# A change to a kernel

A Trainium2 kernel in raw Bass. Each change is traced through the code before it is run; then its result is given, and at the end why.

## The inputs

From the reference program:

~~~python
D_MODEL = 1024
BATCH = 1
SEQ = 256
DEPTH = 2
N_MIXERS = 2
N_CONV_LAYERS = (DEPTH + 1) // 2
N_ATTN_LAYERS = DEPTH // 2
D_FF = 2816
CONV_WIDTH = 31
DIFF_HEAD_DIM = 64
N_DIFF_HEADS = D_MODEL // (2 * DIFF_HEAD_DIM)
Q_BLOCK = 128
EPS = 1e-6
kernel_name = "hybrid_conformer_conv_diff_attn_macaron"
_drawn_inputs = setup_inputs
def setup_inputs(seed: int = 0) -> dict:
    key = jax.random.key(seed)
    ks = jax.random.split(key, 24)
    D, F, W, H, d = D_MODEL, D_FF, CONV_WIDTH, N_DIFF_HEADS, DIFF_HEAD_DIM
    NC, NA = N_CONV_LAYERS, N_ATTN_LAYERS
    nrm = lambda k, shape, s: jax.random.normal(k, shape, jnp.float32) * s
    gain = lambda k, shape: 1.0 + nrm(k, shape, 0.02)
    return {
        "x": nrm(ks[0], (BATCH, SEQ, D), 1.0),
        "ffn_norm": gain(ks[1], (DEPTH, 2, D)),
        "ffn_w_in": nrm(ks[2], (DEPTH, 2, D, 2 * F), D ** -0.5),
        "ffn_w_out": nrm(ks[3], (DEPTH, 2, F, D), F ** -0.5),
        "mix_norm": gain(ks[4], (DEPTH, D)),
        "conv_w_in": nrm(ks[5], (NC, D, 2 * D), D ** -0.5),
        "conv_b_in": nrm(ks[6], (NC, 2 * D), 0.02),
        "conv_dw": nrm(ks[7], (NC, W, D), W ** -0.5),
        "conv_dw_b": nrm(ks[8], (NC, D), 0.02),
        "conv_ln_g": gain(ks[9], (NC, D)),
        "conv_ln_b": nrm(ks[10], (NC, D), 0.02),
        "conv_w_out": nrm(ks[11], (NC, D, D), D ** -0.5),
        "conv_b_out": nrm(ks[12], (NC, D), 0.02),
        "attn_w_qkv": nrm(ks[13], (NA, D, 3 * D), D ** -0.5),
        "attn_q_norm": gain(ks[14], (NA, d)),
        "attn_k_norm": gain(ks[15], (NA, d)),
        "attn_lq1": nrm(ks[16], (NA, d), 0.1),
        "attn_lk1": nrm(ks[17], (NA, d), 0.1),
        "attn_lq2": nrm(ks[18], (NA, d), 0.1),
        "attn_lk2": nrm(ks[19], (NA, d), 0.1),
        "attn_subln_g": gain(ks[20], (NA, 2 * d)),
        "attn_w_out": nrm(ks[21], (NA, D, D), D ** -0.5),
    }
def setup_inputs(seed=0):
    import zlib
    import numpy as np
    out = dict(_drawn_inputs(seed))
    spreads = {}
    factors = {'ffn_norm': 3.373,
     'mix_norm': 2.917,
     'conv_b_in': 3.73,
     'conv_ln_g': 3.484,
     'conv_ln_b': 3.742,
     'attn_q_norm': 7.459,
     'attn_k_norm': 7.827,
     'attn_subln_g': 6.488}
    for name, (base, spread) in spreads.items():
        noise = np.random.default_rng([zlib.crc32(name.encode()), seed]).standard_normal(out[name].shape)
        drawn = base * np.exp(spread * noise) if base else spread * noise
        out[name] = __import__('jax').numpy.asarray(drawn.astype(out[name].dtype))
    for name, factor in factors.items():
        out[name] = (out[name] * factor).astype(out[name].dtype)
    return out
~~~

## The kernel

This version passes the check below. Parts that the changes do not touch are left out, as marked.

~~~python
import math
from contextlib import ExitStack
import numpy as np
import concourse.bass as bass
from concourse import mybir
ALU = mybir.AluOpType
ACT = mybir.ActivationFunctionType
F32 = mybir.dt.float32
F32R = mybir.dt.float32r
AX_X = mybir.AxisListType.X
P = 128
D = 1024
T = 256
TT = T // P
KT = D // P
F = 2816
W = 31
PAD = W - 1
# ... lines 19 to 25 left out
CH = 256
FCH = F // CH
BANK = 512
UNIT = 2048
HALF = UNIT // 2
# ... lines 31 to 43 stand in the diff
UNIT0, CHUNK0, OUT0, FFN0 = [], [], [], []
_u = _c = _o = _f = 0
# ... lines 46 to 55 left out
CONV, ATTN = 1, 4
# ... lines 57 to 59 left out
POWER_AT = {key: n for n, key in enumerate(POWERS)}
GROUP = 4
# ... lines 62 to 70 stand in the diff
        def sem(name):
            return ctx.enter_context(nc.semaphore(name))
# ... lines 73 to 76 left out
        xg = sb("xg", [P, TT, D])
# ... lines 78 to 80 left out
        h_hi = sb("h_hi", [P, 2, 2, T], F32R)
        h_lo = sb("h_lo", [P, 2, 2, T], F32R)
# ... lines 83 to 85 left out
        ident = consts[:, 0:P]
        dist = consts[:, P:3 * P]
        ss = sb("ss", [P, 6, TT, 2])
# ... lines 89 to 95 stand in the diff
        pg = ctx.enter_context(nc.psum_tensor("pg", [P, 2, BANK], F32))
        pt = ctx.enter_context(nc.psum_tensor("pt", [P, 2, BANK], F32))
        at = 0
        ab = mix[:, at:at + TT * BANK].rearrange("p (t n) -> p t n", t=TT)
        at += TT * BANK
# ... lines 101 to 131 stand in the diff
        qT = mix[:, at:at + H * T].rearrange("p (h n) -> p h n", h=H)
        at += H * T
# ... lines 134 to 137 left out
        sc = mix[:, at:at + 2 * 2 * T].rearrange("p (s c n) -> p s c n", s=2, c=2)
        at += 2 * 2 * T
# ... lines 140 to 147 stand in the diff
        lam4 = small[:, 4:4 + 4 * DH].rearrange("p (a d) -> p a d", a=4)
        lsum = small[:, 260:262]
# ... lines 150 to 180 left out
        h_hi_done = sem("h_hi_done")
        h_lo_done = sem("h_lo_done")
# ... lines 183 to 196 stand in the diff
        sig_done = sem("sig_done")
        ab_done = sem("ab_done")
        u_turned = sem("u_turned")
        pad_zero = sem("pad_zero")
        u_placed = sem("u_placed")
        tap_done = sem("tap_done")
        c_turned = sem("c_turned")
        ln_b_set = sem("ln_b_set")
        ln_done = [sem(f"ln_done{t}") for t in range(TT)]
# ... lines 206 to 226 left out
        on_done = sem("on_done")
        on_turned = sem("on_turned")
# ... lines 229 to 244 stand in the diff
                return ffn_w_in[layer, which].rearrange("(k p) n -> p k n", p=P), F
            if kind == "conv":
                return conv_w_in[0].rearrange("(k p) n -> p k n", p=P), D
            return attn_w_qkv[0].rearrange("(k p) n -> p k n", p=P), None
        def w_out_source(s):
            kind, layer, which, _ = STAGES[s]
# ... lines 251 to 253 left out
        def _(sp):
# ... lines 255 to 257 left out
            def load_first(s, n, c, part, i=0):
                slot_free(n, i)
                src, apart = w_in_source(s)
                dst = raw[n % RAW][:].rearrange("p (k n) -> p k n", k=4)
                rows = slice(4 * part, 4 * part + 4)
                for g in range(2):
                    if apart is not None:
                        sp.dma_start(dst[:, :, g * CH:(g + 1) * CH],
                                     src[:, rows, bass.ds(c * CH + g * apart, CH)]).then_inc(raw_ready[n % RAW], 16)
                    else:
                        two = slice(4 * part + 2 * g, 4 * part + 2 * g + 2)
                        sp.dma_start(dst[:, 2 * g:2 * g + 2, :],
                                     src[:, two, bass.ds(QKV_CHUNKS[c] * BANK, BANK)]).then_inc(raw_ready[n % RAW], 16)
            def load_second(s, n, c, i=0):
                slot_free(n, i)
                src = w_out_source(s)
                dst = raw[n % RAW][:].rearrange("p (k n) -> p k n", k=2)
                for g in range(2):
                    sp.dma_start(dst[:, g:g + 1, :], src[:, bass.ds(c * 2 + g, 1), :]).then_inc(raw_ready[n % RAW], 16)
# ... lines 277 to 300 left out
            for half in range(2):
                for t in range(TT):
                    sp.wait_ge(x_ready, 4 * 5 + 2 * half + t + 1)
                    sp.dma_start(out[0, t * P:(t + 1) * P, half * BANK:(half + 1) * BANK],
                                 xs[:, t, half * BANK:(half + 1) * BANK]).then_inc(out_stored, 16)
            sp.wait_ge(out_stored, 16 * 4)
        @block.gpsimd
        def _(pool):
# ... lines 309 to 321 stand in the diff
                src, dst = {"turn": lambda: (msq[:, a, :], rstd[:, a, :]), "ln": lambda: (ln_v, ln_r),
                            "qk": lambda: (grp[:, t, :], grr[:, t, :]), "out": lambda: (grp[:, t, 0:GROUP], grr[:, t, 0:GROUP])}[kind]()
                if kind == "turn" and a == CONV:
                    for half in range(2):
                        pool.wait_ge(turned, 4 * CONV + 2 * half + 2)
# ... lines 327 to 329 left out
                pool.wait_ge(mean_done, n + 1)
                nc.gpsimd.tensor_tensor(dst, src, exponent[:, 0:src.shape[-1]], ALU.pow).then_inc(power_done, 1)
# ... lines 332 to 353 stand in the diff
                        for c in range(2):
                            for b, v in enumerate((attn_q_norm, attn_k_norm)):
                                pool.dma_start(gq[c * DH:(c + 1) * DH, b:b + 1],
                                               v[0].rearrange("(d a) -> d a", a=1)).then_inc(at_loaded, 16)
                        pool.dma_start(gs, attn_subln_g[0].rearrange("(d a) -> d a", a=1)).then_inc(at_loaded, 16)
# ... lines 359 to 361 left out
        def _(pe):
            def unit_ready(n, i=0):
                pe.wait_ge(lo_done, 2 * (n + 1) + i * 2 * RING)
            def products(dst, stat_hi, stat_lo, moves, first, last, begins, ends=None):
# ... lines 366 to 371 left out
                for j, (m_hi, _) in enumerate(moves):
                    mm = pe.matmul(dst[j], stat_lo, m_hi, start=False, stop=last)
                    if ends is not None:
                        mm.then_inc(ends, 1)
            def first_unit(n, part, banks, hooks={}, i=0, norm=None):
                if n:
                    unit_ready(n, i)
                else:
                    pe.wait_ge(lo_done, 1)
                hi, lo = w_hi[n % RING], w_lo[n % RING]
                pieces = [(k, t) for k in range(4) for t in range(TT)]
                if norm is not None:
                    pieces.sort(key=lambda piece: piece[1])
                for j, (k, t) in enumerate(pieces):
                    if j in hooks:
                        hooks[j]()
                    if norm is not None and k == 0:
                        pe.wait_ge(a_lo_done, 4 * norm + 2 * part + t + 1)
                    if n == 0 and j == 2:
                        unit_ready(n)
                    kt = 4 * part + k
                    cols = slice(k * BANK, (k + 1) * BANK)
                    tok = slice(t * P, (t + 1) * P)
                    end = kt == KT - 1
                    products([banks[t]], a_hi[:, kt, tok], a_lo[:, kt, tok], [(hi[:, cols], lo[:, cols])],
                             kt == 0, end, j == 0, chunk_done if end else None)
            def second_unit(s, n, left, first, last, hooks={}, i=0, by_tile=False):
                unit_ready(n, i)
                hi, lo = w_hi[n % RING], w_lo[n % RING]
                def part(k, t, halves, end, begins):
# ... lines 402 to 422 left out
            def turn(r, half, t):
                pe.wait_ge(xg_ready, 4 * r + 2 * half + t + 1)
                if half:
                    pe.wait_ge(a_lo_done, 4 * r + t + 1)
                for k in range(4):
# ... lines 428 to 442 stand in the diff
                banks0 = [acc[:, 2 * t, :] for t in range(TT)]
                def turn_hidden(c, i=0):
# ... lines 445 to 449 left out
                    mm.then_inc(hid_turned, 1)
                def hidden_ready(c, i=0):
# ... lines 452 to 458 stand in the diff
                    n = u + 2 + 3 * (c - 1)
                    first_unit(n, 0, banks, {4: lambda: turn_hidden(c - 1, 0)} if first else {}, i)
# ... lines 461 to 472 left out
            def conv(s):
                u, c0 = UNIT0[s], CHUNK0[s]
                chunks = STAGES[s][3]
# ... lines 476 to 482 stand in the diff
                                              hid[:, t, k * P:(k + 1) * P], ident)
                    mm.then_inc(u_turned, 1)
                for c in range(chunks):
                    banks = [(acc if c % 2 else pg)[:, t, :] for t in range(TT)]
                    if c >= 2:
                        pe.wait_ge(chunk_out, 2 * (c0 + c - 1))
                    if c == 0:
                        enter(s, banks)
# ... lines 491 to 533 stand in the diff
                    second_unit(s, u + 2 * chunks + w, a_left(w), w == 0, w == KT // 2 - 1)
            def attn(s):
# ... lines 536 to 644 left out
        def _(act):
# ... lines 646 to 652 left out
            def tick(n, i=0, mid=None):
                if n + AHEAD < UNITS:
                    round_half(n + AHEAD, 0, i)
                if mid is not None:
                    mid()
                if n + AHEAD < UNITS:
                    round_half(n + AHEAD, 1, i)
            def turn(r, half, t):
                act.wait_ge(turned, 4 * r + 2 * half + t + 1)
                nc.scalar.copy(a_hi[:, 4 * half:4 * half + 4, t * P:(t + 1) * P],
                               pt[:, t, :].rearrange("p (k n) -> p k n", k=4)).then_inc(a_hi_done, 1)
# ... lines 664 to 672 left out
            def enter(s):
                n = UNIT0[s] + AHEAD
                for half in range(2):
                    for t in range(TT):
                        turn(s, half, t)
                    for t in range(TT):
                        square(s, half, t)
                    round_half(n, half)
            def ffn(s):
                f, u, c0 = FFN0[s], UNIT0[s], CHUNK0[s]
                def gate(c, i=0):
                    for t in range(TT):
                        act.wait_ge(chunk_done, 2 * (c0 + c) + t + 1 + i * 4)
                        src = pg[:, t, 0:CH] if c else acc[:, 2 * t, 0:CH]
                        nc.scalar.activation(sil[:, t, :], src, ACT.Silu,
                                             scale=rstd[:, s, t:t + 1]).then_inc(silu_done, 1)
                def hidden(c, i=0):
                    act.wait_ge(hid_turned, FCH * f + c + 1 + i * 2)
                    nc.scalar.copy(h_hi[:, c % 2, :, :].rearrange("p k n -> p (k n)"), pt[:, 0, :]).then_inc(h_hi_done, 1)
# ... lines 692 to 707 left out
                if s:
                    tick(u + 1)
# ... lines 710 to 719 stand in the diff
                    n = u + 2 + 3 * (c - 1)
                    if not skip_first:
# ... lines 722 to 735 left out
            def conv(s):
                u, c0 = UNIT0[s], CHUNK0[s]
# ... lines 738 to 765 stand in the diff
                        tick(u + 2 * c, 0, lambda: place(c - 1))
# ... lines 767 to 788 stand in the diff
                tick(u + 2 * chunks)
                for w in range(1, 4):
                    tick(u + 2 * chunks + w)
            def attn(s):
                u, c0 = UNIT0[s], CHUNK0[s]
                def take(c):
                    for t in range(TT):
                        act.wait_ge(chunk_done, 2 * (c0 + c) + t + 1)
                        src = acc[:, 2 + t, :] if c % 2 else pg[:, t, :]
                        if c not in Q_OR_K:
                            nc.scalar.activation(vv[:, t, (c // 3) * BANK:(c // 3 + 1) * BANK], src, ACT.Copy,
                                                 scale=rstd[:, s, t:t + 1]).then_inc(qkv_out, 1)
                            continue
                        m = Q_OR_K.index(c)
                        if m and t == 0:
                            act.wait_ge(q_turned, TT * m)
                        nc.scalar.activation(xg[:, 0, t * BANK:(t + 1) * BANK], src, ACT.Copy,
                                             scale=rstd[:, s, t:t + 1])
                        nc.scalar.activation(xg[:, 1, t * BANK:(t + 1) * BANK], src, ACT.Square,
                                             scale=rstd[:, s, t:t + 1]).then_inc(qkv_out, 1)
                def place_q(m):
                    dst, a = (qT, 0) if m % 2 == 0 else (kT, 1)
                    if m == 0:
                        act.wait_ge(at_loaded, 16 * 9)
                    for t in range(TT):
                        act.wait_ge(q_turned, 2 * m + t + 1)
                        nc.scalar.activation(dst[:, GROUP * (m // 2):GROUP * (m // 2 + 1), t * P:(t + 1) * P],
                                             pt[:, t, :].rearrange("p (k n) -> p k n", k=4), ACT.Copy,
                                             scale=gq[:, a:a + 1]).then_inc(q_placed, 1)
                def set_bias(h):
                    if h >= 2:
                        act.wait_ge(mx_done, 2 * h - 2)
                    nc.scalar.activation(bias[:, h % 2, :], dist, ACT.Copy, scale=-2.0 ** (-8.0 * (h + 1) / H)).then_inc(bias_set, 1)
# ... lines 822 to 828 left out
                def place_p(n):
# ... lines 830 to 833 left out
                    nc.scalar.copy(aT[:, n % 2, :, :].rearrange("p b n -> p (b n)")[:, 0:keys],
                                   pt[:, 0, 0:keys]).then_inc(p_placed, 1)
# ... lines 836 to 929 left out
        def _(dve):
            links = [0]
            def link(ins):
                links[0] += 1
                ins.then_inc(step, 1)
                dve.wait_ge(step, links[0])
# ... lines 936 to 942 left out
            def tick(n, i=0, mid=None):
                if n + AHEAD < UNITS:
                    rest_half(n + AHEAD, 0, i)
                if mid is not None:
                    mid()
                if n + AHEAD < UNITS:
                    rest_half(n + AHEAD, 1, i)
# ... lines 950 to 972 left out
            def enter(s, scale):
                if s == 0:
                    for half in range(2):
                        for t in range(TT):
                            times_gain(s, half, t)
                    for t in range(TT):
                        turn_rest(s, 0, t)
                    for n in range(3):
                        rest_half(n, 0)
                        rest_half(n, 1)
                    for t in range(TT):
                        turn_rest(s, 1, t)
                    token_factors(s)
                    rest_half(3, 0)
                    rest_half(3, 1)
                    tick(UNIT0[s])
                    return
                n = UNIT0[s] + AHEAD
                for t in range(TT):
                    update(s, 0, t, scale)
                    times_gain(s, 0, t)
                for t in range(TT):
                    update(s, 1, t, scale)
                    turn_rest(s, 0, t)
                    times_gain(s, 1, t)
                rest_half(n, 0)
                for t in range(TT):
                    turn_rest(s, 1, t)
                token_factors(s)
                rest_half(n, 1)
            def ffn(s):
                f, u, c0 = FFN0[s], UNIT0[s], CHUNK0[s]
                def gated(c, i=0):
                    for t in range(TT):
                        dve.wait_ge(silu_done, 2 * (FCH * f + c) + t + 1 + i * 4)
                        src = pg[:, t, CH:2 * CH] if c else acc[:, 2 * t, CH:2 * CH]
                        nc.vector.scalar_tensor_tensor(out=hid[:, t, :], in0=src,
                                                       scalar=rstd[:, s, t:t + 1], in1=sil[:, t, :],
                                                       op0=ALU.mult, op1=ALU.mult).then_inc(chunk_out, 1)
                def hidden(c, i=0):
                    dve.wait_ge(h_hi_done, FCH * f + c + 1 + i * 2)
                    nc.vector.tensor_tensor(h_lo[:, c % 2, :, :].rearrange("p k n -> p (k n)"), pt[:, 0, :],
                                            h_hi[:, c % 2, :, :].rearrange("p k n -> p (k n)").bitcast(F32),
                                            ALU.subtract).then_inc(h_lo_done, 1)
                if s:
                    tick(u + 1)
# ... lines 1019 to 1026 stand in the diff
                    n = u + 2 + 3 * (c - 1)
                    if not skip_first:
# ... lines 1029 to 1042 left out
            def conv(s):
                u, c0 = UNIT0[s], CHUNK0[s]
                chunks = STAGES[s][3]
                def glu(c):
                    src = acc if c % 2 else pg
                    dve.wait_ge(bin_loaded[c * CH // BANK], 16)
                    for t in range(TT):
                        dve.wait_ge(chunk_done, 2 * (c0 + c) + t + 1)
                        nc.vector.scalar_tensor_tensor(
                            out=ab[:, t, :].rearrange("p (g n) -> p g n", g=2),
                            in0=src[:, t, :].rearrange("p (g n) -> p g n", g=2),
                            scalar=rstd[:, s, t:t + 1], in1=b_in[:, :, c * CH:(c + 1) * CH],
                            op0=ALU.mult, op1=ALU.add).then_inc(ab_done, 1)
# ... lines 1056 to 1120 stand in the diff
                    mm = nc.vector.tensor_tensor(xs[:, t, :], xs[:, t, :], b_out, ALU.add)
                link(mm)
                for w in range(1, 4):
                    tick(u + 2 * chunks + w)
            def attn(s):
# ... lines 1126 to 1136 left out
                def norm(scaled, t, n, power, done):
# ... lines 1138 to 1140 left out
                    nc.vector.tensor_tensor(groups(scaled, t, n), groups(scaled, t, n), factors, ALU.mult).then_inc(done, 1)
                def mean_squares(t, n, under):
                    g = grp[:, t, 0:BANK // n]
                    link(nc.vector.reduce_sum(g, groups(halves(1), t, n), AX_X))
                    nc.vector.tensor_scalar(g, g, under / n, under * EPS, ALU.mult, ALU.add).then_inc(mean_done, 1)
# ... lines 1146 to 1239 left out
            for s, (kind, _, _, _) in enumerate(STAGES):
                enter(s, 0.5 if s and STAGES[s - 1][0] == "ffn" else 1.0)
                {"ffn": ffn, "conv": conv, "attn": attn}[kind](s)
# ... lines 1243 to 1255 stand in the diff
        arrays[f"in_{name}"] = a
        args.append(nc.dram_tensor(f"in_{name}", a.shape, mybir.dt.from_np(a.dtype), kind="ExternalInput").ap())
    away = np.arange(P)[:, None] + P - np.arange(2 * P)[None, :]
# ... lines 1259 to 1264 stand in the diff
~~~

## The check

Each version is built for the chip and then run in the instruction-level simulator with its race detector on. The run must end, and the outputs must be finite and agree with the reference within bounds. A version can fail by a data race, a semaphore race, a deadlock, NaN or inf, wrong values, a read of memory that it has not written, or a refusal by the build. The simulator fills memory that was never written with NaN and refuses most reads of bytes that still belong to an earlier tile.

## Change 1, to the kernel above

~~~diff
--- before.py
+++ after.py
@@ -31,13 +31,16 @@
 RAW = 3
 RING = 6
 AHEAD = 4
-MIX = 7600
-VK = 4
-PK = KT - VK
-SLOTS = 3
-DIAGS = 2 * SLOTS
+MIX = 7552
+VK = 3
 ROWS = W + 3
-HEAD, STEP, TAIL = 3, 2 * SLOTS, 4
+PC = 64
+GROUPS = (D - VK * P) // PC
+SHIFTS = 16
+LAG = SHIFTS - 1
+HALVES = 2 * GROUPS
+HALF_COLS = SHIFTS * PC
+DIAG_RING = 4
 STAGES = [("ffn", 0, 0, FCH), ("conv", 0, 0, 2 * D // BANK), ("ffn", 0, 1, FCH),
           ("ffn", 1, 0, FCH), ("attn", 1, 0, 3 * D // BANK), ("ffn", 1, 1, FCH)]
 SECOND = {"ffn": FCH, "conv": KT // 2, "attn": KT // 2}
@@ -62,9 +65,11 @@
 QKV_CHUNKS = [0, 2, 4, 1, 3, 5]
 Q_OR_K = [0, 1, 3, 4]
 STEPS = H * TT
-def trunk(nc, x, ffn_norm, ffn_w_in, ffn_w_out, mix_norm, conv_w_in, conv_b_in, conv_dw, conv_dw_b,
-          conv_ln_g, conv_ln_b, conv_w_out, conv_b_out, attn_w_qkv, attn_q_norm, attn_k_norm,
-          attn_lq1, attn_lk1, attn_lq2, attn_lk2, attn_subln_g, attn_w_out, shape_consts, out):
+EARLY = 4
+TAPS_DONE = [VK * W - EARLY - 2, VK * W - EARLY - 1, VK * W]
+def trunk(nc, x, ffn_norm, ffn_w_in, ffn_w_out, mix_norm, conv_w_in, conv_b_in, conv_w_out, conv_b_out,
+          attn_w_qkv, attn_q_norm, attn_k_norm, attn_lq1, attn_lk1, attn_lq2, attn_lk2, attn_subln_g,
+          attn_w_out, shape_consts, conv_table, conv_diags, out):
     with ExitStack() as ctx:
         def sb(name, shape, dt=F32):
             return ctx.enter_context(nc.sbuf_tensor(name, shape, dt))
@@ -89,7 +94,7 @@
         rstd = sb("rstd", [P, 6, TT])
         msq = sb("msq", [P, 6, TT])
         exponent = sb("exponent", [P, 8])
-        more_diags = sb("more_diags", [P, 2, DIAGS - 3, P], F32R)
+        diags = sb("diags", [P, DIAG_RING, HALF_COLS])
         mix = sb("mix", [P, MIX])
         junk = mix[:, 0:2 * BANK].rearrange("p (t n) -> p t n", t=TT)
         acc = ctx.enter_context(nc.psum_tensor("acc", [P, 4, BANK], F32))
@@ -101,31 +106,26 @@
         sg = sil
         up = mix[:, at:at + VK * (PAD + T)].rearrange("p (k n) -> p k n", k=VK)
         at += VK * (PAD + T)
+        up2 = mix[:, at:at + GROUPS * (LAG + P)].rearrange("p (g n) -> p g n", g=GROUPS)
+        at += GROUPS * (LAG + P)
         cv = mix[:, at:at + KT * T].rearrange("p (k n) -> p k n", k=KT)
         at += KT * T
-        rows = cv[:].rearrange("p k n -> p (k n)")[0:ROWS, 0:D]
+        cv2 = cv[:, VK:KT, :].rearrange("p k (h n) -> p (k h) n", h=2)
+        table = mix[:, at:at + KT * ROWS + GROUPS]
         chan = mix[:, at:at + KT * ROWS].rearrange("p (k w) -> p k w", k=KT)
         at += KT * ROWS
-        tap_hi = mix[:, at:at + PK * W].rearrange("p (k w) -> p k w", k=PK).bitcast(F32R)
-        at += PK * W
-        tap_lo = mix[:, at:at + PK * W].rearrange("p (k w) -> p k w", k=PK)
-        at += PK * W
+        group_b = mix[:, at:at + GROUPS]
+        at += GROUPS
         b_out = mix[:, at:at + D]
         at += D
-        bn = mix[:, at:at + 24].rearrange("p (t a s) -> p t a s", t=TT, a=2)
-        at += 24
-        mv = mix[:, at:at + 4].rearrange("p (t a) -> p t a", t=TT)
+        bn = mix[:, at:at + 48].rearrange("p (t a s) -> p t a s", t=2, a=4)
+        at += 48
+        mv = mix[:, at:at + 4].rearrange("p (t a) -> p t a", t=2)
         at += 4
         ln_v, ln_r, ln_b = mix[:, at:at + 2], mix[:, at + 2:at + 4], mix[:, at + 4:at + 5]
         at += 5
         warm = mix[:, at:at + 1]
         at += 1
-        in_h = [h[:].rearrange("p a k n -> p (a k n)") for h in (h_hi, h_lo)]
-        up_hi, up_lo = (h[:, 0:2 * (PAD + T)].rearrange("p (k n) -> p k n", k=2) for h in in_h)
-        def diag(part, d):
-            slot, here = d % DIAGS, 3
-            first = 2 * (PAD + T) + slot * P
-            return in_h[part][:, first:first + P] if slot < here else more_diags[:, part, slot - here, :]
         assert at <= MIX
         b_in = xg
         at = 0
@@ -140,8 +140,8 @@
         aT = hs[:, 0, :, :].rearrange("p t (b n) -> p t b n", n=P)
         bias = hs[:, 1, :, :]
         o_sb = gain[:, 0, :].rearrange("p (t n) -> p t n", t=TT)
-        small = mix[:, at:at + 400]
-        at += 400
+        small = mix[:, at:at + 384]
+        at += 384
         assert at <= MIX
         gq = small[:, 0:2]
         gs = small[:, 2:3]
@@ -183,14 +183,9 @@
         acc_done = sem("acc_done")
         out_stored = sem("out_stored")
         step = sem("step")
-        rows_loaded = sem("rows_loaded")
-        rows_turned = sem("rows_turned")
-        chan_set = sem("chan_set")
-        tap_lo_set = sem("tap_lo_set")
+        table_loaded = sem("table_loaded")
         b_out_loaded = sem("b_out_loaded")
-        up_lo_set = sem("up_lo_set")
-        diag_hi_set = sem("diag_hi_set")
-        diag_lo_set = sem("diag_lo_set")
+        diag_loaded = [sem(f"diag_loaded{i}") for i in range(DIAG_RING)]
         diag_used = sem("diag_used")
         cv_taken = sem("cv_taken")
         bin_loaded = [sem("bin_loaded0"), sem("bin_loaded1")]
@@ -229,16 +224,10 @@
         o_hi_done = sem("o_hi_done")
         o_lo_done = sem("o_lo_done")
         block = ctx.enter_context(nc.Block())
-        def over_taps(engine, pair, do, after_head=None):
-            for j in range(HEAD):
-                do(pair * W + j, j, 0)
-            if after_head is not None:
-                after_head()
-            with engine.Fori(0, (W - HEAD - TAIL) // STEP) as i:
-                for j in range(HEAD, HEAD + STEP):
-                    do(pair * W + j, i * STEP + j, i)
-            for j in range(W - TAIL, W):
-                do(pair * W + j, j, 0)
+        def sums(g):
+            return acc[:, 2 + g % 2, 0:P]
+        def by_parity(j):
+            return (pg, pt)[j // 2][:, j % 2, :].rearrange("p (i n) -> p i n", i=2)
         def w_in_source(s):
             kind, layer, which, _ = STAGES[s]
             if kind == "ffn":
@@ -309,13 +298,16 @@
             gains = [ffn_norm[0, 0], mix_norm[0], ffn_norm[0, 1], ffn_norm[1, 0], mix_norm[1], ffn_norm[1, 1]]
             def load_gain(n):
                 pool.dma_start(gain[:, n % 2, :], gains[n].partition_broadcast(P)).then_inc(gain_loaded[n % 2], 16)
+            def load_diags(h):
+                if h >= DIAG_RING:
+                    pool.wait_ge(diag_used, h - DIAG_RING + 1)
+                pool.dma_start(diags[:, h % DIAG_RING, :], conv_diags[h]).then_inc(diag_loaded[h % DIAG_RING], 16)
             pool.wait_ge(x_loaded[TT - 1], 16)
             load_gain(1)
-            pool.dma_start(rows[0:W, :], conv_dw[0]).then_inc(rows_loaded, 16)
-            for a, v in enumerate((conv_dw_b, conv_ln_g, conv_ln_b)):
-                pool.dma_start(rows[W + a:W + a + 1, :], v).then_inc(rows_loaded, 16)
+            pool.dma_start(table, conv_table).then_inc(table_loaded, 16)
             pool.dma_start(b_out, conv_b_out[0].partition_broadcast(P)).then_inc(b_out_loaded, 16)
             nc.gpsimd.memset(up[:, :, 0:PAD], 0.0).then_inc(pad_zero, 1)
+            nc.gpsimd.memset(up2[:, :, 0:LAG], 0.0).then_inc(pad_zero, 1)
             nc.gpsimd.memset(exponent[:, :], -0.5).then_inc(exponent_set, 1)
             pool.wait_ge(exponent_set, 1)
             for n, (kind, a, t) in enumerate(POWERS):
@@ -332,22 +324,12 @@
                 if kind == "turn" and a < 4:
                     pool.wait_ge(xg_ready, 4 * (a + 1))
                     load_gain(a + 2)
+                if kind == "turn" and a == 0:
+                    for h in range(DIAG_RING):
+                        load_diags(h)
                 if kind == "turn" and a == CONV:
-                    pool.wait_ge(tap_lo_set, 1)
-                    def lower(n, j, i):
-                        if n >= SLOTS:
-                            pool.wait_ge(diag_used, n - SLOTS + 1 + i * STEP)
-                        for b in range(2):
-                            mm = nc.gpsimd.tensor_tensor(diag(1, 2 * n + b), ident,
-                                                         tap_lo[:, 2 * (n // W) + b, bass.ds(j, 1)].to_broadcast([P, P]),
-                                                         ALU.mult)
-                        mm.then_inc(diag_lo_set, 1)
-                    pool.wait_ge(acc_done, 4 * CONV)
-                    pool.wait_ge(pad_zero, 1)
-                    for padded in (up_hi, up_lo):
-                        nc.gpsimd.tensor_copy(padded[:, :, 0:PAD], up[:, 0:2, 0:PAD]).then_inc(pad_zero, 1)
-                    for pair in range(PK // 2):
-                        over_taps(pool, pair, lower)
+                    for h in range(DIAG_RING, HALVES):
+                        load_diags(h)
                 if kind == "turn" and a == CONV + 1:
                     pool.wait_ge(x_ready, 4 * (CONV + 1))
                     with nc.allow_non_contiguous_dma(reason="per-feature vectors, once"):
@@ -428,15 +410,10 @@
                     mm = pe.transpose(pt[:, t, k * P:(k + 1) * P],
                                       xg[:, t, half * BANK + k * P:half * BANK + (k + 1) * P], ident)
                 mm.then_inc(turned, 1)
-            def enter(s, banks, extra=None):
+            def enter(s, banks):
                 turn(s, 0, 1)
                 first_unit(UNIT0[s], 0, banks, {5: lambda: turn(s, 1, 0), 6: lambda: turn(s, 1, 1)}, norm=s)
-                first_unit(UNIT0[s] + 1, 1, banks, {0: extra} if extra is not None else {}, norm=s)
-            def turn_rows():
-                pe.wait_ge(rows_loaded, 16 * 4)
-                for k in range(KT):
-                    mm = pe.transpose(acc[:, 3, k * ROWS:(k + 1) * ROWS], rows[:, k * P:(k + 1) * P], ident[0:ROWS, 0:ROWS])
-                mm.then_inc(rows_turned, 1)
+                first_unit(UNIT0[s] + 1, 1, banks, norm=s)
             def ffn(s):
                 f, u, o0 = FFN0[s], UNIT0[s], OUT0[s]
                 banks = [pg[:, t, :] for t in range(TT)]
@@ -452,7 +429,7 @@
                     pe.wait_ge(h_lo_done, FCH * f + c + 1 + i * 2)
                 def left(slot):
                     return lambda k: (h_hi[:, slot, k, :], h_lo[:, slot, k, :])
-                enter(s, banks0, turn_rows if s == 0 else None)
+                enter(s, banks0)
                 def chunk(c, b, i, first):
                     if c > 1:
                         pe.wait_ge(chunk_out, 2 * (o0 + c) + i * 4)
@@ -476,7 +453,7 @@
                 def turn_u(c):
                     pe.wait_ge(chunk_out, 2 * (c0 + c + 1))
                     if c >= 2:
-                        pe.wait_ge(u_placed, c - 1)
+                        pe.wait_ge(u_placed, 2 * c - 2)
                     for k in range(2):
                         for t in range(TT):
                             mm = pe.transpose(pt[:, c % 2, (2 * k + t) * P:(2 * k + t + 1) * P],
@@ -491,43 +468,59 @@
                     else:
                         first_unit(u + 2 * c, 0, banks, {4: lambda: turn_u(c - 1)})
                         first_unit(u + 2 * c + 1, 1, banks)
-                for pair in range(PK // 2):
-                    first = chunks - PK // 2 + pair
-                    if pair:
-                        pe.wait_ge(u_placed, first + 1)
-                    pe.wait_ge(up_lo_set, pair + 1)
-                    pe.wait_ge(pad_zero, 3)
-                    def shifted(n, j, i):
-                        pe.wait_ge(diag_hi_set, n + 1 + i * STEP)
-                        pe.wait_ge(diag_lo_set, n + 1 + i * STEP)
-                        begins, ends = n % W == 0, n % W == W - 1
-                        for b in range(2):
-                            dst = acc[:, 2 - 2 * pair + b, 0:T]
-                            d_hi, d_lo = diag(0, 2 * n + b), diag(1, 2 * n + b)
-                            u_hi, u_lo = up_hi[:, b, bass.ds(j, T)], up_lo[:, b, bass.ds(j, T)]
-                            pe.matmul(dst, d_hi, u_hi, start=begins, stop=False)
-                            pe.matmul(dst, d_hi, u_lo, start=False, stop=False)
-                            mm = pe.matmul(dst, d_lo, u_hi, start=False, stop=ends)
+                def taps(g):
+                    pe.wait_ge(u_placed, VK + g // 2 + 1)
+                    if g >= 2:
+                        pe.wait_ge(cv_taken, g - 1)
+                    for h in (2 * g, 2 * g + 1):
+                        pe.wait_ge(diag_loaded[h % DIAG_RING], 16 * (h // DIAG_RING + 1))
+                        for i in range(SHIFTS // 2):
+                            b = h % 2 * (SHIFTS // 2) + i
+                            mm = pe.matmul(sums(g), diags[:, h % DIAG_RING, i * P:(i + 1) * P],
+                                           up2[:, g, LAG - b:LAG - b + P], start=b == 0, stop=b == SHIFTS - 1)
                         mm.then_inc(diag_used, 1)
-                    over_taps(pe, pair, shifted, (lambda: turn_u(chunks - 1)) if pair == 0 else None)
-                for k0, k1 in ((4, 6), (0, 4), (6, 8)):
-                    for t, banks in enumerate((pg, pt)):
-                        for k in range(k0, k1):
-                            a = k // 4
-                            if t == 0 and k % 2 == 0:
-                                if k < VK:
-                                    pe.wait_ge(tap_done, W * (k + 2))
-                                else:
-                                    pe.wait_ge(cv_taken, k - VK + 2)
-                            mm = pe.transpose(banks[:, a, (k % 4) * P:(k % 4 + 1) * P], cv[:, k, t * P:(t + 1) * P], ident)
-                        if k0 != 4:
-                            mm.then_inc(c_turned, 1)
+                def turn_group(g):
+                    pe.wait_ge(cv_taken, g + 1)
+                    k, half = VK + g // 2, g % 2
+                    at = k % 2 * P + half * PC
+                    return pe.transpose(by_parity(k // 2)[:, :, at:at + PC], cv2[:, g, :], ident)
+                def turn_tile(k):
+                    pe.wait_ge(tap_done, TAPS_DONE[k])
+                    for i in range(2):
+                        mm = pe.transpose(by_parity(k // 2)[:, i, k % 2 * P:(k % 2 + 1) * P],
+                                          cv[:, k, :].rearrange("p (m i) -> p i m", i=2)[:, i, :], ident)
+                    return mm
+                pe.wait_ge(pad_zero, 2)
+                taps(0)
+                taps(1)
+                turn_u(chunks - 1)
+                for g in range(2, 6):
+                    taps(g)
+                pe.wait_ge(u_placed, KT)
+                taps(6)
+                for g in (2, 3):
+                    turn_group(g)
+                taps(7)
+                turn_group(4)
+                turn_group(5).then_inc(c_turned, 1)
+                taps(8)
+                turn_group(6)
+                taps(9)
+                turn_group(7)
+                for g in (0, 1):
+                    turn_group(g)
+                turn_tile(0)
+                turn_tile(1).then_inc(c_turned, 1)
+                turn_tile(2).then_inc(c_turned, 1)
+                turn_group(8)
+                turn_group(9).then_inc(c_turned, 1)
                 for j in range(KT // 2):
-                    for t in range(TT):
-                        pe.wait_ge(ln_done[t], j // 2 + 1)
+                    for i in range(2):
+                        pe.wait_ge(ln_done[i], j // 2 + 1)
+                    for i in range(2):
                         for k in range(2):
-                            mm = pe.transpose((pt if j % 2 else pg)[:, j // 2, k * T + t * P:k * T + (t + 1) * P],
-                                              xg[:, t, (2 * j + k) * P:(2 * j + k + 1) * P], ident)
+                            mm = pe.transpose((pg, pt)[j // 2][:, j % 2, k * T + i * P:k * T + (i + 1) * P],
+                                              xg[:, i, (2 * j + k) * P:(2 * j + k + 1) * P], ident)
                     mm.then_inc(n_turned, 1)
                 for w in range(KT // 2):
                     pe.wait_ge(s_lo_done, w + 1)
@@ -710,10 +703,6 @@
                 act.wait_ge(power_done, POWER_AT["turn", s, 0] + 1)
                 gate(0)
                 if s == 0:
-                    act.wait_ge(rows_turned, 1)
-                    nc.scalar.copy(chan[:].rearrange("p k w -> p (k w)"), acc[:, 3, 0:KT * ROWS]).then_inc(chan_set, 1)
-                    act.wait_ge(chan_set, 1)
-                    nc.scalar.copy(tap_hi, chan[:, VK:KT, 0:W]).then_inc(chan_set, 1)
                     tick(u + 1)
                 tick(u + 2, 0, lambda: hidden(0))
                 def chunk(c, i, skip_first):
@@ -738,28 +727,24 @@
                 chunks = STAGES[s][3]
                 def place(c):
                     act.wait_ge(u_turned, c + 1)
-                    dst = up[:, 2 * c:2 * c + 2, :] if 2 * c < VK else up_hi
-                    if 2 * c > VK:
-                        act.wait_ge(diag_used, W * (c - VK // 2))
-                    nc.scalar.copy(dst[:, :, PAD:PAD + T],
-                                   pt[:, c % 2, :].rearrange("p (k n) -> p k n", k=2)).then_inc(u_placed, 1)
+                    for k in (2 * c, 2 * c + 1):
+                        src = pt[:, c % 2, k % 2 * T:(k % 2 + 1) * T]
+                        if k < VK:
+                            mm = nc.scalar.copy(up[:, k, PAD:PAD + T], src)
+                        else:
+                            for half in range(2):
+                                for i in range(2):
+                                    mm = nc.scalar.copy(up2[i * PC:(i + 1) * PC, 2 * (k - VK) + half, LAG:LAG + P],
+                                                        src[half * PC:(half + 1) * PC, :].rearrange("p (m i) -> p i m", i=2)[:, i, :])
+                        mm.then_inc(u_placed, 1)
                 def sigmoids(c):
                     for t in range(TT):
                         act.wait_ge(ab_done, 2 * c + t + 1)
                         nc.scalar.activation(sg[:, t, :], ab[:, t, CH:2 * CH], ACT.Sigmoid).then_inc(sig_done, 1)
-                def upper(n, j, i):
-                    if n >= SLOTS:
-                        act.wait_ge(diag_used, n - SLOTS + 1 + i * STEP)
-                    for b in range(2):
-                        mm = nc.scalar.activation(diag(0, 2 * n + b), ident, ACT.Copy,
-                                                  scale=tap_hi[:, 2 * (n // W) + b, bass.ds(j, 1)].bitcast(F32))
-                    mm.then_inc(diag_hi_set, 1)
-                def take(pair):
-                    act.wait_ge(diag_used, W * (pair + 1))
-                    for b in range(2):
-                        k = VK + 2 * pair + b
-                        nc.scalar.activation(cv[:, k, :], acc[:, 2 - 2 * pair + b, 0:T], ACT.Identity,
-                                             bias=chan[:, k, W:W + 1]).then_inc(cv_taken, 1)
+                def take(g):
+                    act.wait_ge(diag_used, 2 * (g + 1))
+                    nc.scalar.activation(cv2[:, g, :], sums(g), ACT.Identity, bias=group_b[:, g:g + 1]).then_inc(cv_taken, 1)
+                act.wait_ge(table_loaded, 16)
                 enter(s)
                 for c in range(chunks):
                     if c:
@@ -767,22 +752,26 @@
                     tick(u + 2 * c + 1)
                     if c < chunks - 1:
                         sigmoids(c)
-                over_taps(act, 0, upper, lambda: sigmoids(chunks - 1))
+                sigmoids(chunks - 1)
+                take(0)
+                take(1)
                 place(chunks - 1)
-                over_taps(act, 1, upper, lambda: take(0))
-                take(1)
+                for g in range(2, GROUPS):
+                    take(g)
                 nc.scalar.activation(warm, chan[:, 0, 0:1], ACT.Silu)
                 act.wait_ge(power_done, POWER_AT["ln", 0, 0] + 1)
                 act.wait_ge(ln_b_set, 1)
                 for a in range(2):
-                    nc.scalar.activation(xg[:, 1, a * BANK:(a + 1) * BANK], pt[:, a, :], ACT.Identity,
+                    nc.scalar.activation(xg[:, 1, a * BANK:(a + 1) * BANK].rearrange("p (b n) -> p b n", b=2),
+                                         (pg, pt)[a][:, :, T:2 * T], ACT.Identity,
                                          bias=ln_b, scale=ln_r[:, 1:2]).then_inc(ln_done[1], 1)
                 for j in range(KT // 2):
                     act.wait_ge(n_turned, j + 1)
                     for k in range(2):
                         kt = 2 * j + k
-                        mm = nc.scalar.activation(cv[:, kt, :], (pt if j % 2 else pg)[:, j // 2, k * T:(k + 1) * T], ACT.Silu,
-                                                  bias=chan[:, kt, W + 2:W + 3], scale=chan[:, kt, W + 1:W + 2])
+                        mm = nc.scalar.activation(cv[:, kt, :].rearrange("p (m i) -> p i m", i=2),
+                                                  (pg, pt)[j // 2][:, j % 2, k * T:(k + 1) * T].rearrange("p (i m) -> p i m", i=2),
+                                                  ACT.Silu, bias=chan[:, kt, W + 2:W + 3], scale=chan[:, kt, W + 1:W + 2])
                     mm.then_inc(act_done, 1)
                     act.wait_ge(act_done, j + 1)
                     nc.scalar.copy(a_hi[:, 2 * j:2 * j + 2, :], cv[:, 2 * j:2 * j + 2, :]).then_inc(s_hi_done, 1)
@@ -1019,8 +1008,6 @@
                 power_ready("turn", s, 0)
                 gated(0)
                 if s == 0:
-                    dve.wait_ge(chan_set, 2)
-                    nc.vector.tensor_tensor(tap_lo, chan[:, VK:KT, 0:W], tap_hi.bitcast(F32), ALU.subtract).then_inc(tap_lo_set, 1)
                     tick(u + 1)
                 tick(u + 2, 0, lambda: hidden(0))
                 def chunk(c, i, skip_first):
@@ -1056,65 +1043,67 @@
                     for t in range(TT):
                         dve.wait_ge(sig_done, 2 * c + t + 1)
                         nc.vector.tensor_tensor(hid[:, t, :], ab[:, t, 0:CH], sg[:, t, :], ALU.mult).then_inc(chunk_out, 1)
-                def first_tap(c):
-                    dve.wait_ge(u_placed, c + 1)
-                    for k in (2 * c, 2 * c + 1):
-                        nc.vector.tensor_scalar(cv[:, k, :], up[:, k, 0:T], chan[:, k, 0:1], chan[:, k, W:W + 1],
-                                                ALU.mult, ALU.add).then_inc(tap_done, 1)
-                def more_taps(c, start, stop, step):
-                    with dve.Fori(0, (stop - start) // step) as i:
-                        for j in range(start, start + step):
-                            for b, k in enumerate((2 * c, 2 * c + 1)):
-                                dve.wait_ge(tap_done, 2 * (W * c + j - 1) + b + 1 + i * 2 * step)
-                                nc.vector.scalar_tensor_tensor(
-                                    out=cv[:, k, :], in0=up[:, k, bass.ds(i * step + j, T)],
-                                    scalar=chan[:, k, bass.ds(i * step + j, 1)], in1=cv[:, k, :],
-                                    op0=ALU.mult, op1=ALU.add).then_inc(tap_done, 1)
-                def lower_input(c):
-                    dve.wait_ge(u_placed, c + 1)
-                    nc.vector.tensor_tensor(up_lo[:, :, PAD:PAD + T], pt[:, c % 2, :].rearrange("p (k n) -> p k n", k=2),
-                                            up_hi[:, :, PAD:PAD + T].bitcast(F32), ALU.subtract).then_inc(up_lo_set, 1)
-                dve.wait_ge(pad_zero, 1)
+                def tap(k, j):
+                    if j == 0:
+                        dve.wait_ge(u_placed, k + 1)
+                        mm = nc.vector.tensor_scalar(cv[:, k, :], up[:, k, 0:T], chan[:, k, 0:1], chan[:, k, W:W + 1],
+                                                     ALU.mult, ALU.add)
+                    else:
+                        dve.wait_ge(tap_done, tapped[k])
+                        mm = nc.vector.scalar_tensor_tensor(out=cv[:, k, :], in0=up[:, k, j:j + T], scalar=chan[:, k, j:j + 1],
+                                                            in1=cv[:, k, :], op0=ALU.mult, op1=ALU.add)
+                    mm.then_inc(tap_done, 1)
+                    tapped[VK] += 1
+                    tapped[k] = tapped[VK]
+                tapped = [0] * (VK + 1)
+                dve.wait_ge(pad_zero, 2)
+                dve.wait_ge(table_loaded, 16)
                 power_ready("turn", s, 0)
                 tick(u + 1)
                 glu(0)
                 tick(u + 2)
                 tick(u + 3)
                 glu(1)
-                first_tap(0)
-                more_taps(0, 1, 5, 2)
+                for j in range(0, EARLY):
+                    tap(0, j)
+                    tap(1, j)
                 tick(u + 4)
+                glu(2)
+                for j in range(EARLY, 2 * EARLY):
+                    tap(0, j)
+                    tap(1, j)
+                    tap(2, j - EARLY)
                 tick(u + 5)
-                glu(2)
-                more_taps(0, 5, 9, 2)
-                tick(u + 6)
-                lower_input(2)
-                tick(u + 7)
                 glu(3)
-                more_taps(0, 9, W - 2, 5)
-                more_taps(0, W - 2, W, 1)
-                first_tap(1)
-                more_taps(1, 1, 3, 1)
-                lower_input(3)
-                more_taps(1, 3, W, 7)
-                for a in range(2):
-                    for t, banks in enumerate((pg, pt)):
-                        dve.wait_ge(c_turned, 2 * a + t + 1)
-                        mm = nc.vector.bn_stats(bn[:, t, a, :], banks[:, a, :])
-                        if a == 1:
-                            link(mm)
-                            link(nc.vector.bn_aggr(mv[:, t, :], bn[:, t, :, :]))
+                for j in range(2 * EARLY, W):
+                    tap(0, j)
+                    tap(1, j)
+                    tap(2, j - EARLY)
+                for j in range(W - EARLY, W):
+                    tap(2, j)
+                assert tapped[:VK] == TAPS_DONE
+                for n, j in enumerate((2, 0, 1, 3)):
+                    dve.wait_ge(c_turned, n + 1)
+                    for i in range(2):
+                        mm = nc.vector.bn_stats(bn[:, i, j, :], by_parity(j)[:, i, :])
+                link(mm)
+                for i in range(2):
+                    mm = nc.vector.bn_aggr(mv[:, i, :], bn[:, i, :, :])
+                link(mm)
                 nc.vector.tensor_scalar(ln_v, mv[:, :, 1], EPS, None, ALU.add).then_inc(mean_done, 1)
                 power_ready("ln", 0, 0)
                 nc.vector.scalar_tensor_tensor(out=ln_b, in0=mv[:, 1, 0:1], scalar=-1.0, in1=ln_r[:, 1:2],
                                                op0=ALU.mult, op1=ALU.mult).then_inc(ln_b_set, 1)
                 for a in range(2):
-                    nc.vector.tensor_scalar(xg[:, 0, a * BANK:(a + 1) * BANK], pg[:, a, :],
-                                            mv[:, 0, 0:1], ln_r[:, 0:1], ALU.subtract, ALU.mult).then_inc(ln_done[0], 1)
+                    nc.vector.tensor_scalar(xg[:, 0, a * BANK:(a + 1) * BANK].rearrange("p (b n) -> p b n", b=2),
+                                            (pg, pt)[a][:, :, 0:T], mv[:, 0, 0:1], ln_r[:, 0:1],
+                                            ALU.subtract, ALU.mult).then_inc(ln_done[0], 1)
                 for j in range(KT // 2):
                     dve.wait_ge(s_hi_done, j + 1)
                     nc.vector.tensor_tensor(a_lo[:, 2 * j:2 * j + 2, :], cv[:, 2 * j:2 * j + 2, :],
                                             a_hi[:, 2 * j:2 * j + 2, :].bitcast(F32), ALU.subtract).then_inc(s_lo_done, 1)
+                tick(u + 6)
+                tick(u + 7)
                 dve.wait_ge(b_out_loaded, 16)
                 tick(u + 2 * chunks)
                 for t in range(TT):
@@ -1243,13 +1232,26 @@
             for half in range(2):
                 for t in range(TT):
                     update(len(STAGES), half, t, 0.5)
-NAMES = ["x", "ffn_norm", "ffn_w_in", "ffn_w_out", "mix_norm", "conv_w_in", "conv_b_in", "conv_dw", "conv_dw_b",
-         "conv_ln_g", "conv_ln_b", "conv_w_out", "conv_b_out", "attn_w_qkv", "attn_q_norm", "attn_k_norm",
-         "attn_lq1", "attn_lk1", "attn_lq2", "attn_lk2", "attn_subln_g", "attn_w_out"]
+NAMES = ["x", "ffn_norm", "ffn_w_in", "ffn_w_out", "mix_norm", "conv_w_in", "conv_b_in", "conv_w_out", "conv_b_out",
+         "attn_w_qkv", "attn_q_norm", "attn_k_norm", "attn_lq1", "attn_lk1", "attn_lq2", "attn_lk2", "attn_subln_g",
+         "attn_w_out"]
+def conv_layouts(dw, dw_b, ln_g, ln_b):
+    per = np.concatenate([dw, dw_b[None], ln_g[None], ln_b[None]], axis=0)
+    per = per.T.reshape(KT, P, ROWS).transpose(1, 0, 2).reshape(P, KT * ROWS)
+    late = dw_b[VK * P:].reshape(GROUPS, PC).T
+    table = np.concatenate([per, np.concatenate([late, late], axis=0)], axis=1)
+    taps = dw[::-1, VK * P:].reshape(W, GROUPS, PC)
+    spread = np.zeros((GROUPS, 2, PC, 2 * SHIFTS, PC), np.float32)
+    c = np.arange(PC)
+    for q in range(W):
+        spread[:, 0, c, q, c] = taps[q]
+        spread[:, 1, c, q + 1, c] = taps[q]
+    spread = spread.reshape(GROUPS, P, 2, HALF_COLS).transpose(0, 2, 1, 3).reshape(HALVES, P, HALF_COLS)
+    return np.ascontiguousarray(table), np.ascontiguousarray(spread)
 def kernel(**inputs):
     import concourse.bacc as bacc
     from concourse.bass_utils import run_bass_kernel_spmd as run
-    nc = bacc.Bacc("TRN2", target_bir_lowering=False, num_devices=1)
+    nc = bacc.Bacc("TRN2", target_bir_lowering=False, num_devices=1, dynamic_dma_scratch_size=4096)
     arrays, args = {}, []
     for name in NAMES:
         a = np.ascontiguousarray(inputs[name])
@@ -1259,6 +1261,10 @@
     consts = np.concatenate([np.eye(P), np.where(away < 0, FAR, away)], axis=1).astype(np.float32)
     arrays["in_consts"] = consts
     args.append(nc.dram_tensor("in_consts", consts.shape, F32, kind="ExternalInput").ap())
+    table, spread = conv_layouts(*(np.asarray(inputs[n])[0] for n in ("conv_dw", "conv_dw_b", "conv_ln_g", "conv_ln_b")))
+    for name, a in (("in_conv_table", table), ("in_conv_diags", spread)):
+        arrays[name] = a
+        args.append(nc.dram_tensor(name, a.shape, mybir.dt.from_np(a.dtype), kind="ExternalInput").ap())
     y = nc.dram_tensor("out_y", (1, T, D), F32, kind="ExternalOutput").ap()
     trunk(nc, *args, y)
     return run(nc, [arrays], core_ids=[0]).results[0]["out_y"]
~~~

### Trace

**Step 1. Hunks in order.**
- Constants: MIX 7552, VK 3, GROUPS 10, SHIFTS 16, LAG 15, HALVES 20, DIAG_RING 4, plus EARLY and TAPS_DONE.
- `trunk` takes `conv_table` and `conv_diags`. `more_diags` becomes `diags` [P,4,1024] F32.
- The mix layout adds `up2`, `cv2`, `table` and `group_b`. `bn` is 48 wide and `small` is 384.
- Semaphores: `table_loaded` and `diag_loaded[4]` replace the row and diagonal ones. `sums` uses acc banks 2 and 3; `by_parity` uses pg and pt.
- Pool: table load, two pad memsets, 20 diagonal loads.
- PE: no row turn; `taps`, `turn_group`, `turn_tile`, new LN turns.
- ACT: `place` spreads by time parity, `take(g)`, LN by parity.
- DVE: unrolled taps on three tiles, four-bank stats, ticks 6 and 7 moved late.
- Host: `conv_layouts`, scratch 4096.

**Step 2. Mix space.** Conv side: 1024+858+1430+2048+282+1024+48+4+5+1 = 6724, below 7552. Attention side: qT 2048, with kT and vv of 2048 each if the omitted lines hold them, sc 1024 and small 384 give 7552 exactly. The assertion holds. The tail of `small` past 262 is in omitted lines.

**Step 3. SBUF total.** `diags` takes 16384 bytes against 3072 removed, and mix loses 192: +13120. If the scratch was the 16 KiB carveout the Trainium skill gives (SBUF page), 4096 returns 12288, so growth is 832. Estimating omitted declarations by their uses: raw 24576, w_hi/w_lo 98304, xs+xg 16384, a_hi+a_lo 16384, gain 8192, h 8192, hs 4096, consts 1536, small ones 224, diags 16384, mix 30208. The sum is 224480 against about 225,100. It fits by about 600 bytes, though several terms are inferred.

**Step 4. Is the convolution algebra right?** The host has `taps = dw[::-1]`, so taps[q] multiplies u[t-q]. Stationary slot s = 2b+i', input parity i: q = 2(b)+i'-i = s-i. The host writes slot q for input 0 and q+1 for input 1; q=30 reaches slot 31 of 32. Moving data is `up2[:, g, LAG - b:...]`: b=0 starts at 15, b=15 at 0. The last column is 142 of 143. Half 0 holds slots 0..15, so b 0..7. The index 2g+half matches `reshape(HALVES...)`. In `spread[:, 0, c, q, c]` the advanced indices are adjacent, giving (10,64), which equals taps[q].

**Step 5. Table.** `per` becomes (128, 8*34), with bias, gain and beta at W, W+1 and W+2. `late` doubled gives (128,10). ACT and DVE both wait on `table_loaded` 16 before use. Argument order matches the signature.

**Step 6. place.** For c=1, k=2 goes to `up` and k=3 to up2 groups 0,1. u_placed runs 1..8. The copies move partitions 64..127 to 0..63 at quadrant starts; the Trainium skill does not state a ban. `turn_u(3)` waits 4, and place(1) gives exactly 4, so pt bank 1 is free. `turn_u(2)` waits 2. taps(0) needs 4, taps(2) needs 5, taps(6) needs 7 and comes after the wait for KT.

**Step 7. Diagonal ring.** Load h=4 waits diag_used 1; h=19 waits 16. taps(0) waits 16 on slots 0 and 1; h=4 waits 32 on slot 0; h=19 waits 80 on slot 3. One load per slot is in flight at a time. `take(g)` waits 2(g+1) and taps(g) waits cv_taken g-1, releasing bank 2+g%2. The Pool reaches the "ln" power only after its loads, which need only diag_used 16, available before LN.

**Step 8. Can the new order deadlock?** PE: taps 0, 1, turn_u(3), taps 2... ACT: sigmoids(3), take 0, 1, place(3), take 2... sigmoids(3) needs DVE glu(3), which needs place(1) for tap(2,0). place(1) precedes it on ACT. turn_u(3) then gets chunk_out, and place(3) follows. No cycle.

**Step 9. Late ticks.** DVE defers units u+10 and u+11. PE chunk 3 uses u+6 and u+7, made by ticks u+2 and u+3. ACT rounds u+11 early; with RAW=3 its slot belonged to u+8, lowered at tick u+4. PE needs u+10 only after LN. Units stay in order, so lo_done counts keep their meaning. The hid overwrite remains guarded, because sigmoids(c) follow place(c-1).

**Step 10. Tap counts.** 8, then 20, then 89, then 93. The last tap(0,30) is 87, tap(1,30) 88 and tap(2,30) 93: equal to TAPS_DONE [87,88,93]. Each tap waits for its own predecessor on the same tile.

**Step 11. Transposes and stats.** pt0 takes groups 2..5 (c_turned 1, j=2). pg0 takes tiles 0,1 (2, j=0). pg1 takes groups 0,1 and tile 2 (3, j=1). pt1 takes groups 6..9 (4, j=3). While DVE reads one bank, PE writes another. The [P,2,64] output against a [P,128] input agrees in element order; builder acceptance of that shape is not shown. Stats: 4 blocks of 6 per parity, linked before `bn_aggr`.

**Step 12. LN reads.** DVE reads `(pg, pt)[a][:, :, 0:T]` and ACT reads `(pg, pt)[a][:, :, T:2 * T]`, the same two banks on all partitions. ACT is released by ln_b_set, and DVE starts its a=0 read right after that instruction. Nothing orders the two. The Trainium skill (PSUM page) says read against read on one bank and quadrant collides on silicon. The earlier version kept DVE on pg and ACT on pt. The bytes are disjoint and neither writes, so a byte-based race detector sees no pair; whether the simulator checks banks for two readers is not shown.

**Step 13. Writes after LN.** PE waits ln_done of both parities at j//2+1 before writing bank j. At j=0 both a=0 reads are done, and a=1 reads are in pt. Silu writes `(m i)` from `(i m)`, restoring token order. The acc banks are free for the output, since cv_taken 10 was awaited.

**Step 14. Weighing.** Values, counts and queue orders hold. The riskiest access is the unordered same-bank read pair of step 12, which would be B if the check covers two readers. Next is the tight SBUF total, closed only by estimate. With no writer in the pair, the forecast is a pass with a real reserve for B.

Verdict before the run: it passes the check (chance of passing: 62 in 100).

### Result

The version failed with a data race.

~~~text
PsumBankConflict: PSUM bank conflict (core 0): Activation READ(pg) and the earlier DVE READ(pg) both use PSUM bank 4, partitions 0-31, and nothing orders them: the earlier instruction is DVE instruction #265 and engine Activation is only synchronized with DVE instructions through #264.
Prior Instruction I-5614 : DVE TensorScalarPtr out=[dt.float32@xg_set:[[2048, 128], [1, 512]]] in=[dt.float32@pg_set:[[1024, 128], [512, 2], [1, 256]], dt.float32@mix_set+6714:[[7552, 128], [1, 1]], dt.float32@mix_set+6720:[[7552, 128], [1, 1]]] op0=AluOpType.subtract reverse0=False op1=AluOpType.mult reverse1=False apply_transpose=False is_tensor_scalar_addr=False is_scalar_tensor_tensor=False is_tensor_tensor_scan=False negate_second_output=False  update:S[ln_done0]++1
Current Instruction I-4315 : ACT Activation wait:S[ln_b_set]>=1 out=[dt.float32@xg_set+1024:[[2048, 128], [1, 512]]] in=[dt.float32@pg_set+256:[[1024, 128], [512, 2], [1, 256]], dt.float32@mix_set+6722:[[7552, 128], [1, 1]], dt.float32@mix_set+6721:[[7552, 128], [1, 1]], 0] func=ActivationFunctionType.Identity  update:S[ln_done1]++1
~~~

## Trying a fix

Step 12 of the trace found this. Its DVE a=0 read is instruction #265, I-5614; the ACT read is I-4315, released by `ln_b_set` through #264. Both use bank 4, `pg`. ACT must wait for `ln_done[0]` before each read, including the same slip on `pt`.

~~~diff
--- before.py
+++ after.py
@@ -763,4 +763,5 @@
                 act.wait_ge(ln_b_set, 1)
                 for a in range(2):
+                    act.wait_ge(ln_done[0], a + 1)
                     nc.scalar.activation(xg[:, 1, a * BANK:(a + 1) * BANK].rearrange("p (b n) -> p b n", b=2),
                                          (pg, pt)[a][:, :, T:2 * T], ACT.Identity,
~~~

ACT reads `pg` after DVE's first increment and `pt` after its second, so neither pair shares a bank unordered. DVE's reads do not wait for these ACT reads, so no cycle arises, and PE's `ln_done` counts still cover both parities. No space is added. The remaining risk is a second fault that the stop hid: the rest of LN, the late ticks or the attention use of the shortened `small`. Chance of passing: 82 in 100.

The patched version passed the check.

The pass, in the simulator and not on a chip, confirms that the added wait removes the reported conflict. It orders both pairs, though no run tested the `pt` wait alone. The patch cures the fault and keeps the parity split. It gives up overlap between the two reads of one tensor; DVE's `pt` read may still overlap ACT's `pg` read.

## Why change 1 failed

The check's message and the PSUM page decide it: two engines on one bank and quadrant need an order, even when both only read. Before the change, separate tensors protected these reads. On a chip, overlap of the reads is likely from their release and would do harm: the page reports `PSUM_COLLISION` on 20 of 20 executes for ScalarE-read with VectorE-read, disjoint columns included, mostly with wrong data.

The trace in hindsight. Step 12 found the exact pair and cited the rule, then left it open because "whether the simulator checks banks for two readers is not shown". The list of failures names a data race without saying whether a PSUM bank conflict counts as one, but the quoted rule counts reads against reads, which was reason to forecast that failure. Step 14 then wrote "With no writer in the pair, the forecast is a pass", against the rule that step 12 had quoted.

Step 11's "While DVE reads one bank, PE writes another" holds: `c_turned` releases the banks in the order j = 2, 0, 1, 3, and each bank's last transpose carries its increment.

Step 3's margin of about 600 bytes rests on inferred terms. The patched version adds no storage and passed, so the allocation fits, but the run does not confirm that figure.

To carry over. When a change moves PSUM accesses of different engines, list the banks and quadrants of each pair that nothing orders, and count a shared bank and quadrant as a conflict, two readers of disjoint columns included.
